# A change to a kernel

A Trainium2 kernel in raw Bass. Each change is traced through the code before it is run; then its result is given, and at the end why.

## The inputs

From the reference program:

~~~python
D_MODEL = 1024
BATCH = 1
SEQ = 512
DEPTH = 1
CHUNK = 64
N_MEM = 256
EPS = 1e-6
NEG_INF = -1e30
N_NORMS = 6
BRANCH_DIM = D_MODEL // 2
N_BRANCH = 3
HEAD_DIM = 64
A_Q_HEADS = BRANCH_DIM // HEAD_DIM
A_KV_HEADS = 2
A_GROUP = A_Q_HEADS // A_KV_HEADS
A_Q_DIM = A_Q_HEADS * HEAD_DIM
A_KV_DIM = A_KV_HEADS * HEAD_DIM
WINDOW = 128
WINDOW_CHUNKS = WINDOW // CHUNK
ATT_BLOCK = 128
SGU_CHUNK = 128
SGU_GROUPS = 4
SGU_DIM = BRANCH_DIM
SGU_GROUP_DIM = SGU_DIM // SGU_GROUPS
POOL_WINDOWS = (2, 4, 8, 16)
POOL_GROUPS = 4
POOL_DIM = BRANCH_DIM
POOL_GROUP_DIM = POOL_DIM // POOL_GROUPS
IN_SIZES = (A_Q_DIM, A_KV_DIM, A_KV_DIM, SGU_DIM, SGU_DIM, POOL_DIM, N_BRANCH * D_MODEL)
IN_DIM = A_Q_DIM + 2 * A_KV_DIM + 2 * SGU_DIM + POOL_DIM + N_BRANCH * D_MODEL
MEM_HEADS = 4
MEM_HEAD_DIM = 128
MEM_DIM = MEM_HEADS * MEM_HEAD_DIM
D_FF = 4 * D_MODEL
MLA_HEADS = 8
MLA_Q_RANK = 384
MLA_KV_RANK = 256
MLA_NOPE_DIM = 64
MLA_ROPE_DIM = 32
MLA_V_DIM = 64
FOX_HEADS = 8
def setup_inputs(seed=0):
    out = dict(first_inputs(seed))
    for name, value in second_inputs(seed + 1).items():
        if name != "x":
            out[name + "_2"] = value
    return out
def setup_inputs(seed=0):
    import zlib
    import numpy as np
    out = dict(_drawn_inputs(seed))
    spreads = {}
    factors = {'attn_sinks': 8.0,
     'b_ada_2': 8.0,
     'norm1_g_2': 8.0,
     'mla_qa_g_2': 8.0,
     'mla_kva_g_2': 8.0,
     'w_uq_2': 4.902,
     'mla_q_g_2': 8.0,
     'mla_k_g_2': 8.0,
     'fox_q_g_2': 8.0,
     'fox_k_g_2': 8.0,
     'b_f_2': 4.184,
     'norm2_g_2': 8.0}
    for name, (base, spread) in spreads.items():
        noise = np.random.default_rng([zlib.crc32(name.encode()), seed]).standard_normal(out[name].shape)
        drawn = base * np.exp(spread * noise) if base else spread * noise
        out[name] = __import__('jax').numpy.asarray(drawn.astype(out[name].dtype))
    for name, factor in factors.items():
        out[name] = (out[name] * factor).astype(out[name].dtype)
    return out
~~~

## The kernel

This version passes the check below. Parts that the changes do not touch are left out, as marked.

~~~python
import math
from contextlib import ExitStack
import numpy as np
import concourse.bass as bass
from concourse import mybir
F32 = mybir.dt.float32
U32 = mybir.dt.uint32
I32 = mybir.dt.int32
ALU = mybir.AluOpType
ACT = mybir.ActivationFunctionType
AX_X = mybir.AxisListType.X
P = 128
SEQ = 512
NT = SEQ // P
HALVES = 2
TH = NT // HALVES
W = TH * P
D = 1024
KB = D // P
N_MEM = 256
EPS = 1e-6
FAR = 1e30
FF_BLOCKS = 32
CH = 1024
RING = 5
ADA_RING = 8
TOPK = 16
HEADS = 8
N_KEYS = 128
QK = 96
FQK = 66
ROPE_HALF = 16
POOL_PAD = 16
CW = W + POOL_PAD
ROWS_PER_TILE = HEADS * TOPK
HALF_ROWS = TH * ROWS_PER_TILE
N_ROWS_ALL = NT * ROWS_PER_TILE
U_BUFS = 8
V_BUFS = 8
PH = 2
PAIR = PH * TOPK
PAIRS = HEADS // PH
GT = P // TOPK
V_LAG = PAIR + 8
V_HELD = 24
HELD_FROM = 8
CG = 32
N_CG = P // CG
PER_HEAD = TOPK // N_CG
PER_PAIR = PH * PER_HEAD
WIDE = N_CG * P
V_ALONE = N_ROWS_ALL - V_LAG
def v_place(n):
    m = n - V_ALONE
    if m < 0:
        return 0, n % V_BUFS, n // V_BUFS
    k = m % (U_BUFS + V_BUFS)
    if k < U_BUFS:
        return 1, k, N_ROWS_ALL // U_BUFS + m // (U_BUFS + V_BUFS)
    return 0, k - U_BUFS, V_ALONE // V_BUFS + m // (U_BUFS + V_BUFS)
def group_of(n):
    return PER_HEAD * (n % N_CG) + n % TOPK // N_CG
COLS = {}
# ... lines 64 to 68 left out
N_COLS = _at
ROWS = {}
# ... lines 71 to 74 left out
N_ROWS = _at
CST = {"ident": slice(0, 128), "mask_band": slice(128, 384), "mask_causal": slice(384, 896),
       "inv_freq": slice(896, 912), "iota": slice(912, 944), "tri": slice(944, 1072), "nibble": slice(1072, 1104),
       "place": slice(1104, 1112), "group": slice(1112, 1128)}
N_CST = 1128
STREAM = (("sgu_v", 4), ("pool_c", 4), ("sgu_u", 4), ("v_attn", 1), ("q_attn", 4), ("k_attn", 1),
# ... lines 81 to 83 left out
N_CHUNKS = sum(n for _, n in STREAM)
FIRST_CHUNK = {}
# ... lines 86 to 89 left out
ORDER = [list(range(N_CHUNKS)),
         [c for c in range(N_CHUNKS) if not FIRST_CHUNK["kv_mem_k"] <= c < FIRST_CHUNK["q_mem"]]]
OUTS = (("ss0", 1), ("sgu_v", 2), ("ss_mem", 1), ("pool_c", 4), ("sgu_u", 4), ("v_attn", 2), ("q_attn", 4), ("k_attn", 1), ("sp", 4), ("pooled", 4),
# ... lines 93 to 96 left out
ONCE = ("ss0", "ss_mem", "kv_mem_k", "kv_mem_v", "mod_cols", "mod_rows", "ss_next")
LIN = [{}, {}]
# ... lines 99 to 106 left out
SQUARES = [{}, {}]
# ... lines 108 to 114 left out
ADDED = {key: n + 1 for n, key in enumerate(((0, "z1"), (0, "z2"), (0, "z3")))}
def ks_out(h, t):
    return (2 if h == 0 else 4 * h + 4 if h < HEADS - 1 else 4 * h + 2) + t
STAGES = ("norm0", "sgu", "qkv", "band", "sp", "branch0", "branch1", "branch2", "out", "norm1", "q_mem", "mem", "o_mem",
          "norm2", "up", "down", "norm3", "cq", "lat", "fox_qk", "turn", "mla", "fturn", "fox", "o2", "h2", "pq", "end")
MAGIC = 12582912.0
TWO_PI_A = 6.28125
TWO_PI_B = 0.0019350051879882812
TWO_PI_C = 2 * math.pi - TWO_PI_A - TWO_PI_B
class Steps:
    def __init__(self, eng, own):
        self.eng, self.own, self.count = eng, own, {}
    def __call__(self, ins, sem=None):
        sem = self.own if sem is None else sem
        n = self.count.get(sem.name, 0) + 1
        self.count[sem.name] = n
        ins.then_inc(sem, 1)
        self.eng.wait_ge(sem, n)
class Pace:
    HEAD, BOTH, TAIL, BEHIND = 2.6, 3.6, 1.9, 6.0
    def __init__(self):
        self.mark, self.lin = {}, []
    def at(self, hf, stage, part=0.0):
        a = self.mark[hf, stage]
        b = self.mark[hf, STAGES[STAGES.index(stage) + 1]] if stage != "end" else a
        return a + part * (b - a)
    def dot(self, n):
        if n >= HALF_ROWS:
            return math.inf
        first = self.mark[0, "pq"] + 12.0
        return first + self.HEAD * min(n, V_LAG) + self.BOTH * max(n - V_LAG, 0)
    def batch(self, b):
        i = N_CG * b + N_CG - 1
        if i >= HALF_ROWS - V_HELD:
            return math.inf
        last = HALF_ROWS - 1 - V_LAG
        return self.dot(V_LAG + min(i, last)) + max(i - last, 0) * self.TAIL + self.BEHIND
class Between:
    def __init__(self, work):
        self.work, self.next = work, next(work)
    def until(self, now):
        while self.next is not None and self.next <= now:
            self.next = next(self.work, None)
    def rest(self):
        while self.next is not None:
            self.next = next(self.work, None)
# ... lines 161 to 164 left out
    for hf in range(HALVES):
# ... lines 166 to 193 left out
def build(nc, T, out):
    plan = attention_plan()
    pace = Pace()
    with ExitStack() as ctx:
        def sb(name, shape, dt=F32):
            return ctx.enter_context(nc.sbuf_tensor(name, shape, dt))
        def sem(name):
            return ctx.enter_context(nc.semaphore(name))
# ... lines 202 to 205 left out
        def region(lo, *shape):
            n = int(np.prod(shape))
            v = main[:, lo:lo + n]
            if len(shape) == 2:
                return v.rearrange("p (a b) -> p a b", a=shape[0])
            if len(shape) == 3:
                return v.rearrange("p (a b c) -> p a b c", a=shape[0], b=shape[1])
            return v
# ... lines 214 to 290 left out
        at = [0]
        def sm(n):
            at[0] += n
            return small[:, at[0] - n:at[0]]
# ... lines 295 to 319 left out
        def h2_of(t):
            return h2_a[:, t, :] if t < TH else h2_b[:, t - TH, :]
        def row_of(hf, s):
            return mod[:, 2 + s, :] if hf == 0 else rows_b[:, s, :]
        kT_d = nc.dram_tensor("kT_d", (QK, HEADS, W), F32).ap()
        fkT_d = nc.dram_tensor("fkT_d", (FQK, HEADS, W), F32).ap()
        v_mla_d = nc.dram_tensor("v_mla_d", (P, TH, 512), F32).ap()
        v_fox_d = nc.dram_tensor("v_fox_d", (P, TH, 512), F32).ap()
        kmT_d = nc.dram_tensor("kmT_d", (P, 4, N_MEM), F32).ap()
        vm_d = nc.dram_tensor("vm_d", (P, 2, 512), F32).ap()
        rows_d = nc.dram_tensor("rows_d", (1, 3 * D), F32).ap()
        x2_d = nc.dram_tensor("x2_d", (P, TH, D), F32).ap()
        psum = [ctx.enter_context(nc.psum_tensor(f"bank{i}", [P, 512], F32)) for i in range(8)]
# ... lines 333 to 345 left out
        S = {n: sem(n) for n in names}
# ... lines 347 to 352 left out
        def _(sp):
            w = T["w_stream"]
            done = [0]
            def weights(hf, first, last):
                for c in ORDER[hf]:
                    if first <= c < last:
                        n = done[0]
                        if n >= RING:
                            sp.wait_ge(S["w_used"], n - RING + 1)
                        sp.dma_start(ring[:, n % RING, :], w[c]).then_inc(w_landed[n % RING], 16)
                        done[0] += 1
            sp.dma_start(cols[:, :], T["cols"]).then_inc(S["cols_in"], 16)
            o2, pq = FIRST_CHUNK["o2"], FIRST_CHUNK["pq"]
            for hf in range(HALVES):
                if hf == 0:
                    weights(0, 0, o2 + RING - 1)
                else:
# ... lines 370 to 385 left out
                    sp.wait_ge(S["kv_saved"], 32)
                    mla = plan[1, "mla"]["units"]
                    for h in range(HEADS):
                        sp.wait_ge(S["s_ready"], mla[HEADS + h]["u"] + 1)
                        sp.dma_start(kT[0:FQK, h, 0:W], fkT_d[:, h, :]).then_inc(S["fox_back"], 16)
                    sp.wait_ge(S["av_done"], plan[1, "mla"]["end"])
                    sp.dma_start(v_mla[:, 0:TH, :], v_fox_d).then_inc(S["vfox_back"], 16)
                sp.wait_ge(S["av_done"], plan[hf, "fox"]["end"])
                if hf == 0:
                    sp.wait_ge(S["mla_saved"], 32)
# ... lines 396 to 411 left out
            sp.dma_start(x_back, x2_d).then_inc(S["x2_back"], 16)
            for t in range(NT):
                sp.wait_ge(S["y_ready"], t + 1)
                sp.dma_start(out[t * P:(t + 1) * P, :], x_back[:, t, :] if t < TH else x_tok[:, t - TH, :]).then_inc(S["stored"], 16)
            sp.wait_ge(S["stored"], 16 * NT)
        @block.gpsimd
        def _(gp):
# ... lines 419 to 440 left out
            def gather(rows_buf, table, slot, where, landed):
                gp.indirect_dma_start(rows_buf[:, slot, :], None, table,
                                      bass.IndirectOffsetOnAxis(ap=where, axis=0)).then_inc(landed[slot], 16)
            def gather_u(n):
                t, j = n // ROWS_PER_TILE, n % ROWS_PER_TILE
                if j % TOPK == 0:
                    gp.wait_ge(S["routed"], n // TOPK + 1)
                if n == 0:
                    gp.wait_ge(S["h2_ready"], TH)
                    gp.wait_ge(S["rows_saved"], 16)
                if n >= U_BUFS:
                    gp.wait_ge(S["u_used"], n - U_BUFS + 1)
                gather(u_rows, T["peer_u"], n % U_BUFS, idx[:, t % 2, j:j + 1], u_landed)
            def gather_v(n):
                k, col = n // PAIR, n % PAIR // TOPK * TOPK + group_of(n)
                if n % PAIR == 0:
                    gp.wait_ge(S["idxT_ready"], k + 1)
                alone = n - V_ALONE
                if 0 <= alone < U_BUFS:
                    gp.wait_ge(S["u_used"], N_ROWS_ALL - U_BUFS + alone + 1)
                elif alone >= 0:
                    gp.wait_ge(S["v_used"], (n - U_BUFS - V_BUFS) // N_CG + 1)
                elif n >= V_BUFS:
                    gp.wait_ge(S["v_used"], (n - V_BUFS) // N_CG + 1)
                second, slot, _ = v_place(n)
                gather((v_rows, u_rows)[second], T["peer_v"], slot, idx_v[:, k % 4, col:col + 1], (v_landed, u_landed)[second])
            for hf in range(HALVES):
                n0 = hf * HALF_ROWS
                for m in range(HALF_ROWS):
                    gather_u(n0 + m)
                    for first, lag, count in ((n0 - V_HELD, HELD_FROM, V_HELD if hf else 0), (n0, V_LAG, HALF_ROWS)):
                        i = m - lag
                        if 0 <= i < count and i % N_CG == N_CG - 1:
                            for s in range(N_CG):
                                gather_v(first + i - (N_CG - 1) + s)
                for n in range(HALF_ROWS - V_LAG, HALF_ROWS - (0 if hf else V_HELD)):
                    gather_v(n0 + n)
        @block.tensor
        def _(pe):
            chunk = [0]
            release = [0]
            lin = [0]
            clock = [0.0]
            experts_now = [None]
            mm = pe.matmul
            EARLY, LATE, FIRST = 4.0, 5.0, 4.0
            def tick(us):
                clock[0] += us
                if experts_now[0] is not None:
                    experts_now[0].until(clock[0] - LATE)
            def fill():
                if experts_now[0] is not None:
                    experts_now[0].until(clock[0] + EARLY)
            def mmw(o, lhsT, rhs, **kw):
                ins = pe.matmul(o, lhsT, rhs, **kw)
                if release[0]:
                    ins.then_inc(S["w_used"], release[0])
                    release[0] = 0
                return ins
            def take():
                c = chunk[0]
                chunk[0] += 1
                pe.wait_ge(w_landed[c % RING], 16 * (c // RING + 1))
                return ring[:, c % RING, :]
            def bank():
                n = lin[0] - 3
                if n > 0:
                    pe.wait_ge(S["lin_evacuated"], n)
                lin[0] += 1
                return psum[(lin[0] - 1) % 4]
            def results(ins, n=1):
                ins.then_inc(S["lin_ready"], n)
                pace.lin += [clock[0]] * n
            def linear_fm(src, n_chunks, kb=KB, first_wait=None):
                for c in range(n_chunks):
                    w = take()
                    for m in range(KB // kb):
                        b = bank()
                        for k in range(kb):
                            if first_wait is not None and c == 0 and m == 0:
                                first_wait(k)
                            last = mmw(b[:, 0:W], w[:, (m * kb + k) * P:(m * kb + k + 1) * P], src[:, k, :],
# ... lines 523 to 539 left out
            def linear_tok(src, n_chunks, width, kb=KB, first_wait=None):
                banks = [bank() for _ in range(TH)]
                results(tok_chunks(banks, src, 0, n_chunks, n_chunks, width, kb, first_wait), TH)
            norms = [0]
            sq_seen = [0]
            def sums_of_added(hf, name):
                b = bank()
                for k in (0, KB - 1):
                    pe.wait_ge(S["sq_ready"], SQUARES[hf][name] + KB)
                    if k == 0:
                        pe.wait_ge(S["sq_added"], ADDED[hf, name])
                    for t in range(TH):
                        last = mm(b[:, t:t + 1], sqT[:, k, t * P:(t + 1) * P], ones[:, 0:1],
                                  start=k == 0 and t == 0, stop=k == KB - 1, skip_group_check=True)
                sq_seen[0] += KB
                results(last)
            def sums(nb, first=0, sq=sqT, b=None):
                b = bank() if b is None else b
                for k in range(nb):
                    sq_seen[0] += 1
                    pe.wait_ge(S["sq_ready"], sq_seen[0])
                    for t in range(TH):
                        last = mm(b[:, t:t + 1], sq[:, first + k, t * P:(t + 1) * P], ones[:, 0:1],
                                  start=k == 0 and t == 0, stop=k == nb - 1, skip_group_check=True)
                results(last)
            def spread():
                norms[0] += 1
                fill()
                pe.wait_ge(S["diag_ready"], norms[0])
                mm(rbc, ones[:, :], diag[:, :, :], start=True, stop=True).then_inc(S["rbc_ready"], 1)
            def norm(added=None):
                if added in ADDED:
                    sums_of_added(*added)
                else:
                    sums(KB)
                spread()
                clock[0] += 8.0
                fill()
            h_seen = [0]
            def h_block(k):
                pe.wait_ge(S["h_ready"], h_seen[0] + k + 1)
            def attend(hf, kind, each, q_of, k_of, v_of):
# ... lines 582 to 584 left out
                def turned_room(r):
                    if r >= 2:
                        pe.wait_ge(S["pt_copied"], r - 1)
                for i in range(n + 6):
# ... lines 589 to 605 left out
                    if 3 <= i <= n + 2:
                        x = units[i - 3]
                        u, g = x["u"], x["g"]
                        pe.wait_ge(S["pt_copied"], x["r"] + 1)
                        if x["h"] == 0 and g >= 1:
                            pe.wait_ge(S["o_normed"], g)
                        for j, kb_ in enumerate(x["blocks"]):
# ... lines 613 to 624 left out
            def turn_idx(k):
                pe.wait_ge(S["e_ready"], k + 1)
                if k >= 1:
                    pe.wait_ge(S["wide_ready"], PH * k)
                for h in range(PH):
                    last = mm(turn_bank[:, h * TOPK:(h + 1) * TOPK], placed_e[:, h * P:(h + 1) * P], cst[:, CST["group"]],
                              start=True, stop=True)
                last.then_inc(S["idx_turned"], 1)
            def turn_w(k):
                pe.wait_ge(S["w_ready"], k + 1)
                pe.wait_ge(S["idxT_ready"], k + 1)
                for h in range(PH):
                    last = pe.transpose(turn_bank[:, (h + 1) * P:(h + 2) * P], placed_w[:, h * P:(h + 1) * P], ident)
                last.then_inc(S["w_turned"], 1)
            def combine(b):
                for s in range(N_CG):
                    second, slot, before = v_place(N_CG * b + s)
                    pe.wait_ge((v_landed, u_landed)[second][slot], 16 * (before + 1))
                h, i = divmod(b, PER_HEAD)
                t, q = divmod(b, CG)
                if i == 0:
                    pe.wait_ge(S["wide_ready"], h + 1)
                if q == 0 and t >= 1:
                    pe.wait_ge(S["y_freed"], t)
                for half in range(2):
                    for s in range(N_CG):
                        lo = h % PH * WIDE + i * P + s * CG
                        second, slot, _ = v_place(N_CG * b + s)
                        last = mm(y_bank[half][s * CG:(s + 1) * CG, :], w_wide[:, lo:lo + CG],
                                  (v_rows, u_rows)[second][:, slot, half * 512:(half + 1) * 512],
                                  start=q == 0, stop=q == CG - 1, skip_group_check=True)
                last.then_inc(S["v_used"], 1)
            def experts():
                for k in range(NT * PAIRS):
                    b = PER_PAIR * k
                    if k == 0:
                        yield pace.dot(8)
                        turn_idx(0)
                        yield pace.batch(0) - 8.0
                        turn_w(0)
                    for q in range(PER_PAIR):
                        ends_half = (k + 1) % (TH * PAIRS) == 0
                        if q == (4 if ends_half else 1) and k + 1 < NT * PAIRS:
                            yield math.inf if ends_half else pace.batch(b + q) - 1.0
                            turn_idx(k + 1)
                        if q == PER_PAIR - 1 and k + 1 < NT * PAIRS:
                            yield pace.batch(b + q) - 1.0
                            turn_w(k + 1)
                        yield pace.batch(b + q) + (FIRST if (b + q) % CG == 0 else 0.0)
                        combine(b + q)
            def dense(hf):
                def mark(stage):
                    pace.mark[hf, stage] = clock[0]
                mark("norm0")
                mark("sgu")
                if hf == 0:
                    def x0_block(k):
                        pe.wait_ge(S["x0_ready"], k + 1)
                    b_sums, banks = bank(), [bank() for _ in range(TH)]
                    tok_chunks(banks, x0T, 0, 2, 4, 512, first_wait=x0_block)
                    pe.wait_ge(S["ones_ready"], 2)
                    sums(KB, b=b_sums)
# ... lines 687 to 700 left out
                h_seen[0] += KB
                mark("band")
                pe.wait_ge(S["q_zero"], hf + 1)
                if hf:
                    pe.wait_ge(S["prev_ready"], 1)
                attend(hf, "band", 2.0,
                       lambda x: q1T[:, x["h"], x["tl"] * P:(x["tl"] + 1) * P],
                       lambda x, k0, nk: k1T[:, k0:k0 + nk],
                       lambda x, b: v1[:, b, x["h"] // 4 * 64:x["h"] // 4 * 64 + 64])
                mark("sp")
# ... lines 711 to 743 left out
                h_seen[0] += KB
                mark("mem")
                if hf:
                    pe.wait_ge(S["mem_back"], 32)
                attend(hf, "mem", 2.2,
                       lambda x: qmT[:, x["h"], x["tl"] * P:(x["tl"] + 1) * P],
                       lambda x, k0, nk: kmT[:, x["h"], 0:nk],
                       lambda x, b: vm[:, b, x["h"] * P:(x["h"] + 1) * P])
                mark("o_mem")
# ... lines 753 to 777 left out
                for m in range(KB):
                    b = bank()
                    for q in range(4):
                        w = take()
                        for k in range(KB):
                            last = mmw(b[:, 0:W], w[:, k * P:(k + 1) * P], hid[:, q * KB + k, :],
                                       start=q == 0 and k == 0, stop=q == 3 and k == KB - 1)
                        release[0] += 1
                        tick(3.55)
# ... lines 787 to 801 left out
                mark("lat")
                def linear_latent(first, nb, width):
                    ws = []
                    for half in range(2):
# ... lines 806 to 830 left out
                def heads_fm(src, width):
                    for j in range(HEADS // 2):
                        b = bank()
                        for q in range(2):
                            for t in range(TH):
                                last = pe.transpose(b[0:width, (q * TH + t) * P:(q * TH + t + 1) * P], src[:, t, 2 * j + q, :], ident)
                        results(last)
                    tick(6.0)
# ... lines 839 to 896 left out
                if hf == 0:
                    experts_now[0] = Between(experts())
                pe.wait_ge(S["lin_evacuated"], LIN[hf]["pq"])
                pe.wait_ge(S["sub_in"], 16 * (hf + 1))
                def key_scores(h):
                    pe.wait_ge(S["lin_evacuated"], LIN[hf]["pq"] + ((2, 6)[h] if h < 2 else 4 * h))
                    for t in range(TH):
                        b = bank()
                        for p in range(2):
                            last = mm(b[:, p * P:(p + 1) * P], qpT[:, (2 * h + p) % KB, t * P:(t + 1) * P],
                                      sub_keys[:, 2 * h + p, :], start=True, stop=True)
                        results(last)
                    tick(1.0)
# ... lines 910 to 918 left out
            for hf in range(HALVES):
                dense(hf)
            experts_now[0].rest()
        @block.scalar
        def _(ac):
            lin = [0]
            def ready(n=1, between=True):
                lin[0] += n
                if between:
                    experts_now.until(pace.lin[lin[0] - 1])
                ac.wait_ge(S["lin_ready"], lin[0])
                return psum[(lin[0] - 1) % 4]
            def evac(dst, func=ACT.Copy, width=512, rows_=P, src=None, **kw):
                b = ready()
                s = b[0:rows_, 0:width] if src is None else src(b)
                ac.activation(dst, s, func, **kw).then_inc(S["lin_evacuated"], 1)
            def squares(src_of, nb, wait=None, sq=sqT):
                for k in range(nb):
                    if wait is not None:
                        wait(k)
                    ac.activation(sq[:, k, :], src_of(k), ACT.Square).then_inc(S["sq_ready"], 1)
            norms = [0]
            def norm_std(width, std=std):
                norms[0] += 1
                b = ready(between=False)
                if norms[0] > 1:
                    ac.wait_ge(S["diag_ready"], norms[0] - 1)
                ac.activation(std, b[:, 0:TH], ACT.Sqrt, scale=1.0 / width, bias=eps[:, 0:1]).then_inc(S["lin_evacuated"], 1)
            def attend(hf, kind, dst):
                units, ends = plan[hf, kind]["units"], plan[hf, kind]["ends"]
                n = len(units)
                for i in range(n + 6):
                    until(hf, kind, i / (n + 6))
                    if i < n:
# ... lines 953 to 958 left out
                        ac.activation(probs[:, u % 3, 0:nk], s_bank[u % 2][:, 0:nk], ACT.Exp, scale=-1.0,
                                      bias=neg_m[:, pr, x["h"]:x["h"] + 1],
                                      accum_out=row_sum[:, pr, x["h"]:x["h"] + 1]).then_inc(S["p_ready"], 1)
                        if kind == "band" and x["last"]:
                            ac.wait_ge(S["sink_arg"], x["t"] + 1)
                            ac.activation(sink_e[:, pr, :], sink_e[:, pr, :], ACT.Exp).then_inc(S["sink_exp"], 1)
# ... lines 965 to 977 left out
            def gate_exp(k):
                ac.wait_ge(S["gate_arg"], k + 1)
                g = gate_w[:, k % 2, :]
                ac.activation(g, g, ACT.Exp).then_inc(S["gate_exp"], 1)
            def gelu(k):
                ac.wait_ge(S["u_used"], PAIR * (k + 1))
                ac.activation(dots[:, k % 2, :], dots[:, k % 2, :], ACT.Gelu_apprx_tanh).then_inc(S["gl_ready"], 1)
            def widen(h):
                k = h // PH
                ac.wait_ge(S["w_turned"], k + 1)
                if h == 0:
                    ac.wait_ge(S["wide_zero"], 1)
                if h >= PH:
                    ac.wait_ge(S["v_used"], PER_HEAD * (h - PH + 1))
                lo, at_ = h % PH * WIDE, (1 + h % PH) * P
                step = P + GT
                ac.activation(w_wide[:, lo:lo + PER_HEAD * step].rearrange("p (i w) -> p i w", i=PER_HEAD)[:, :, 0:P]
                              .rearrange("p i (s c) -> p i s c", s=N_CG)[:, :, :, 0:GT],
                              turn_bank[:, at_:at_ + P].rearrange("p (s i a) -> p i s a", s=N_CG, i=PER_HEAD),
                              ACT.Copy).then_inc(S["wide_ready"], 1)
            def experts():
                for k in range(NT * PAIRS):
                    b = PER_PAIR * k
                    yield pace.dot(PAIR * k + 20)
                    gate_exp(k)
                    yield pace.dot(PAIR * k + PAIR - 1) + 3.0
                    gelu(k)
                    yield pace.batch(b - 1) if b % (TH * CG) else pace.batch(b) - 6.0
                    widen(PH * k)
                    yield pace.batch(b) - 2.0
                    widen(PH * k + 1)
            experts_now = Between(experts())
            def until(hf, stage, part=0.0):
                if hf:
                    experts_now.until(pace.at(hf, stage, part))
            def dense(hf):
                if hf == 0:
                    ac.dma_start(xT, T["xT"][0]).then_inc(S["x_in"], 16)
                    ac.dma_start(cst[:, :], T["cst"]).then_inc(S["consts_in"], 16)
                    ac.wait_ge(S["x_in"], 16)
                    squares(lambda k: xT[:, k, :], KB)
                    ac.wait_ge(S["ones_ready"], 2)
                    norm_std(D)
# ... lines 1021 to 1027 left out
                for t in range(TH):
                    evac(vS[:, t, :], ACT.Gelu_apprx_tanh, **(dict(scale=rstd[:, t:t + 1]) if hf == 0 else {}))
                if hf == 0:
                    norm_std(D)
# ... lines 1032 to 1048 left out
                evac(k1T[:, P:], width=W)
                until(hf, "band")
                attend(hf, "band", yaT)
                for g in range(4):
                    evac(spT[:, g, :], width=W)
# ... lines 1054 to 1066 left out
                def z_evac(k):
                    b = ready()
                    ac.activation(sqT[:, k, :], b[:, 0:W], ACT.Square).then_inc(S["sq_ready"], 1)
                    ac.activation(zT[:, k, :], b[:, 0:W], ACT.Copy).then_inc(S["lin_evacuated"], 1)
                def residual_squares(k):
                    squares(lambda b: xT[:, b, :], KB, wait=lambda b: ac.wait_ge(S["x_ready"], KB * (3 * hf + k) + b + 1))
# ... lines 1073 to 1089 left out
                for j in range(4):
                    evac(qmT[:, j, :], width=W, scale=-1.0 / math.sqrt(128))
                attend(hf, "mem", ymT)
                for k in range(KB):
                    until(hf, "o_mem", k / KB)
# ... lines 1095 to 1137 left out
                def tok_squares(n, src, width):
                    if n >= 1:
                        ac.wait_ge(S["tok_ss"], 4 * hf + n)
                    ac.wait_ge(S["lin_evacuated"], lin[0])
                    ac.activation(sq_tok[:, 0:TH * HEADS * width].rearrange("p (a d) -> p a d", d=width), src, ACT.Square)\
                      .then_inc(S["tok_std"], 1)
                def tok_std(n, width):
                    ac.wait_ge(S["tok_ss"], 4 * hf + n + 1)
                    ac.activation(r_tok, ss_tok, ACT.Sqrt, scale=1.0 / width, bias=eps[:, 0:1]).then_inc(S["tok_std"], 1)
# ... lines 1147 to 1172 left out
                def heads_fm(dst, width, cut):
                    for j in range(HEADS // 2):
                        evac(dst[0:width, 2 * j:2 * j + 2, cut], src=lambda b: b[0:width, :].rearrange("p (a b) -> p a b", a=2))
# ... lines 1176 to 1219 left out
                def key_scores(h):
                    for t in range(TH):
                        evac(score_of[TH * hf + t][:, 2 * h * P:2 * (h + 1) * P], width=2 * P)
# ... lines 1223 to 1236 left out
        def _(ve):
            st = Steps(ve, S["dve_own"])
            norms = [0]
            def evacuated(n):
                experts_now.until(pace.lin[n - 1])
                ve.wait_ge(S["lin_evacuated"], n)
            def spread(sums_out, std=std, rstd=rstd):
                norms[0] += 1
                ve.wait_ge(S["lin_evacuated"], sums_out + 1)
                st(ve.reciprocal(rstd, std))
                st(ve.tensor_tensor(diag[:, :, :], ident.unsqueeze(1).to_broadcast([P, TH, P]),
                                    rstd.unsqueeze(2).to_broadcast([P, TH, P]), ALU.mult), S["diag_ready"])
                ve.wait_ge(S["rbc_ready"], norms[0])
            def scale_blocks(dst, src, gain, nb, sem_):
                for k in range(nb):
                    st(ve.scalar_tensor_tensor(dst[:, k, :], src[:, k, :], gain[:, k:k + 1], rbc, ALU.mult, ALU.mult), sem_)
            def add_squares(hf, name):
                for k in range(KB - 1):
                    ve.wait_ge(S["sq_ready"], SQUARES[hf][name] + k + 1)
                    if k:
                        st(ve.tensor_tensor(sqT[:, 0, :], sqT[:, 0, :], sqT[:, k, :], ALU.add),
                           S["sq_added"] if k == KB - 2 else None)
            def residual(gain, sums_out):
                spread(sums_out)
                for k in range(KB):
                    st(ve.scalar_tensor_tensor(zT[:, k, :], zT[:, k, :], gain[:, k:k + 1], rbc, ALU.mult, ALU.mult))
                    st(ve.tensor_tensor(xT[:, k, :], xT[:, k, :], zT[:, k, :], ALU.add), S["x_ready"])
            ada_done = [0]
            def ada_to(n):
                while ada_done[0] < n:
                    ada(ada_done[0])
                    ada_done[0] += 1
            def ada(a):
                s = a % 6
                if a == 0:
                    ve.wait_ge(S["ada_b_in"], 16)
                if s == 0:
                    st(ve.tensor_copy(c_now, silu_c[:, a // 6:a // 6 + 1]))
                ve.wait_ge(ada_landed[a % ADA_RING], 16 * (a // ADA_RING + 1))
                st(ve.scalar_tensor_tensor(mod[:, s, :], ada_ring[:, a % ADA_RING, :], c_now[:, 0:1], mod[:, s, :],
                                           ALU.mult, ALU.add), S["ada_used"])
            def attend(hf, kind):
# ... lines 1279 to 1282 left out
                for i in range(n + 5):
                    until(hf, kind, i / (n + 6))
                    if i < n:
# ... lines 1286 to 1291 left out
                        causal = cst[:, CST["mask_causal"]][:, SEQ - nk:]
                        if kind == "band":
                            st(ve.tensor_tensor_reduce(out=s[:, 0:nk], in0=s[:, 0:nk], in1=cst[:, CST["mask_band"]][:, 256 - nk:256],
                                                       scale=1.0, scalar=3.0e38, op0=ALU.add, op1=ALU.min, accum_out=mx[:, pr, h:h + 1]))
                            st(ve.tensor_tensor(low, mx[:, pr, h:h + 1], rows[:, ROWS["sinks"]][:, h:h + 1], ALU.min), S["neg_ready"])
                        elif kind == "mem":
                            st(ve.tensor_reduce(low, s[:, 0:nk], axis=AX_X, op=ALU.min), S["neg_ready"])
                        else:
                            st(ve.tensor_tensor_reduce(out=s[:, 0:nk], in0=s[:, 0:nk], in1=causal, scale=1.0, scalar=3.0e38,
                                                       op0=ALU.add, op1=ALU.min, accum_out=low), S["neg_ready"])
                        if x["last"] and kind == "band":
                            st(ve.tensor_tensor(sink_e[:, pr, :], neg_m[:, pr, :], rows[:, ROWS["sinks"]], ALU.subtract), S["sink_arg"])
                    if i in ends:
                        x = ends[i]
                        g, pr = x["g"], x["g"] % 2
                        ve.wait_ge(S["av_done"], x["u"] + 1)
                        if kind == "band":
                            ve.wait_ge(S["sink_exp"], x["t"] + 1)
                            st(ve.tensor_tensor(row_sum[:, pr, :], row_sum[:, pr, :], sink_e[:, pr, :], ALU.add))
# ... lines 1311 to 1316 left out
            def top16(vals, v_out, i_out):
                st(ve.max(v_out[:, 0:8], vals))
                st(ve.max_index(i_out[:, 0:8], v_out[:, 0:8], vals))
                st(ve.match_replace(vals, v_out[:, 0:8], vals, -3.0e38))
                st(ve.max(v_out[:, 8:16], vals))
                st(ve.max_index(i_out[:, 8:16], v_out[:, 8:16], vals))
            def route(n):
                t, h = n // HEADS, n % HEADS
                hf = t // TH
                hs = slice(h * TOPK, (h + 1) * TOPK)
                best = best_v[:, h % PH * TOPK:(h % PH + 1) * TOPK]
                ve.wait_ge(S["lin_evacuated"], LIN[hf]["pq"] + ks_out(h, t % TH) + 1)
                for p in range(2):
                    if p:
                        yield
                    k = 2 * h + p
                    top16(score_of[t][:, k * P:(k + 1) * P], top_v[:, p * TOPK:(p + 1) * TOPK], top_i[:, p * TOPK:(p + 1) * TOPK])
                yield
                c3 = cand[:, :].rearrange("p (i j) -> p i j", i=TOPK)
                st(ve.tensor_tensor(c3, top_v[:, 0:TOPK].unsqueeze(2).to_broadcast([P, TOPK, TOPK]),
                                    top_v[:, TOPK:].unsqueeze(1).to_broadcast([P, TOPK, TOPK]), ALU.add))
                st(ve.max(best[:, 0:8], cand[:, :]))
                st(ve.max_index(best_i[:, 0:8], best[:, 0:8], cand[:, :]))
                yield
                st(ve.match_replace(cand[:, :], best[:, 0:8], cand[:, :], -3.0e38))
                st(ve.max(best[:, 8:16], cand[:, :]))
                st(ve.max_index(best_i[:, 8:16], best[:, 8:16], cand[:, :]))
                yield
                st(ve.tensor_tensor(best_hi[:, :].rearrange("p (a k) -> p a k", a=2), best_i[:, :].unsqueeze(1).to_broadcast([P, 2, TOPK]),
                                    nibble.rearrange("p (a k) -> p a k", a=2), ALU.bitwise_and))
                oh = onehot[:, :].rearrange("p (a k i) -> p a k i", a=2, i=TOPK)
                def per_entry(v):
                    return v.rearrange("p (a i) -> p a i", a=2).unsqueeze(2).to_broadcast([P, 2, TOPK, TOPK])
                st(ve.tensor_tensor(oh, best_hi[:, :].rearrange("p (a k) -> p a k", a=2).unsqueeze(3).to_broadcast([P, 2, TOPK, TOPK]),
                                    per_entry(cst[:, CST["iota"]]), ALU.is_equal))
                st(ve.tensor_tensor(oh, oh, per_entry(top_i[:, :]), ALU.mult))
                yield
                st(ve.reduce_sum(e_f, onehot[:, :].rearrange("p (k i) -> p k i", i=TOPK), axis=AX_X))
                st(ve.scalar_tensor_tensor(idx[:, t % 2, hs], e_f[:, 0:TOPK], float(N_KEYS), e_f[:, TOPK:], ALU.mult, ALU.add), S["routed"])
            def place_each(v):
                return v.rearrange("p (h s) -> p h s", h=PH).unsqueeze(2).to_broadcast([P, PH, GT, TOPK])
            place_b = place.unsqueeze(1).unsqueeze(3).to_broadcast([P, PH, GT, TOPK])
            def spread_out(v):
                return v.rearrange("p (h a s) -> p h a s", h=PH, a=GT)
            def gather_lists(k):
                if k >= 1:
                    ve.wait_ge(S["idx_turned"], k)
                t, c = k // PAIRS, k % PAIRS * PAIR
                st(ve.tensor_tensor(spread_out(placed_e[:, :]), place_each(idx[:, t % 2, c:c + PAIR]), place_b, ALU.mult), S["e_ready"])
                b3 = best_v[:, :].rearrange("p (h s) -> p h s", h=PH)
                st(ve.tensor_tensor(gate_w[:, k % 2, :].rearrange("p (h s) -> p h s", h=PH), b3,
                                    b3[:, :, 0:1].to_broadcast([P, PH, TOPK]), ALU.subtract), S["gate_arg"])
            def turned_idx(k):
                ve.wait_ge(S["idx_turned"], k + 1)
                if k >= 4:
                    ve.wait_ge(S["v_used"], PER_PAIR * (k - 3))
                st(ve.tensor_copy(idx_v[:, k % 4, :], turn_bank[:, 0:PAIR]), S["idxT_ready"])
            def dot(n):
                t, j = n // ROWS_PER_TILE, n % PAIR
                ve.wait_ge(u_landed[n % U_BUFS], 16 * (n // U_BUFS + 1))
                st(ve.tensor_tensor_reduce(out=u_rows[:, n % U_BUFS, :], in0=u_rows[:, n % U_BUFS, :], in1=h2_of(t), scale=1.0,
                                           scalar=0.0, op0=ALU.mult, op1=ALU.add, accum_out=dots[:, n // PAIR % 2, j:j + 1]), S["u_used"])
            def weigh(k):
                ve.wait_ge(S["gate_exp"], k + 1)
                g3 = gate_w[:, k % 2, :].rearrange("p (h s) -> p h s", h=PH)
                st(ve.reduce_sum(gsum, g3, axis=AX_X))
                st(ve.reciprocal(gsum, gsum))
                st(ve.tensor_tensor(g3, g3, gsum.unsqueeze(2).to_broadcast([P, PH, TOPK]), ALU.mult))
                ve.wait_ge(S["gl_ready"], k + 1)
                st(ve.tensor_tensor(w_tok[:, :], dots[:, k % 2, :], gate_w[:, k % 2, :], ALU.mult))
                if k >= 1:
                    ve.wait_ge(S["w_turned"], k)
                st(ve.tensor_tensor(spread_out(placed_w[:, :]), place_each(w_tok[:, :]), place_b, ALU.mult), S["w_ready"])
            def finish(t):
                ve.wait_ge(S["v_used"], CG * (t + 1))
                for half in range(2):
                    hs = slice(half * 512, (half + 1) * 512)
                    st(ve.tensor_tensor(h2_of(t)[:, hs], y_bank[half][:, :], gate2[:, hs], ALU.mult),
                       S["y_freed"] if half else None)
            def add_back(t):
                if t < TH:
                    ve.wait_ge(S["x2_back"], 16)
                x = x_back[:, t, :] if t < TH else x_tok[:, t - TH, :]
                st(ve.tensor_tensor(x, x, h2_of(t), ALU.add), S["y_ready"])
            def experts():
                for hf in range(HALVES):
                    n0, r0, k0 = hf * HALF_ROWS, hf * TH * HEADS, hf * TH * PAIRS
                    yield pace.dot(n0) - 12.0
                    for r in (r0, r0 + 1):
                        for _ in route(r):
                            yield pace.dot(n0)
                    gather_lists(k0)
                    routing = None
                    for n in range(n0, n0 + HALF_ROWS):
                        k, j = n // PAIR, n % PAIR
                        yield pace.dot(n)
                        dot(n)
                        if j == 6 and k > k0:
                            weigh(k - 1)
                        if j % TOPK == 6 and n // TOPK + 2 < r0 + TH * HEADS:
                            routing = route(n // TOPK + 2)
                        if j % TOPK >= 6 and routing is not None:
                            yield pace.dot(n) + 1.3
                            next(routing, None)
                        if j == 24:
                            turned_idx(k)
                        if j == PAIR - 2 and k + 1 < k0 + TH * PAIRS:
                            for _ in routing:
                                pass
                            gather_lists(k + 1)
                        if hf and n == n0 + HELD_FROM + V_HELD + 10:
                            finish(1)
                            add_back(0)
                            add_back(1)
                        if n == n0 + ROWS_PER_TILE + V_LAG + 4:
                            finish(TH * hf)
                            if hf:
                                add_back(TH)
                    yield pace.dot(n0 + HALF_ROWS - 1) + 6.0
                    weigh(k0 + TH * PAIRS - 1)
                finish(3)
                add_back(3)
            experts_now = Between(experts())
            def until(hf, stage, part=0.0):
                if hf:
                    experts_now.until(pace.at(hf, stage, part))
            def dense(hf):
                lin = LIN[hf]
                def zero_q():
                    st(ve.memset(q1T[64:128, 0:4, :], 0.0))
                    st(ve.memset(q1T[0:64, 4:8, :], 0.0), S["q_zero"])
                if hf == 0:
                    ve.wait_ge(S["cols_in"], 16)
                    ve.wait_ge(S["x_in"], 16)
                    for k in range(KB):
                        st(ve.tensor_scalar(x0T[:, k, :], xT[:, k, :], cols[:, COLS["g0"]][:, k:k + 1], None, ALU.mult), S["x0_ready"])
                    ve.wait_ge(S["consts_in"], 16)
                    spread(lin["ss0"])
                    scale_blocks(hT, xT, cols[:, COLS["g0"]], KB, S["h_ready"])
                    ve.wait_ge(S["sig_c"], 1)
                    st(ve.tensor_tensor(silu_c, silu_c, cols[:, COLS["c"]], ALU.mult), S["silu_ready"])
# ... lines 1458 to 1508 left out
                if hf == 0:
                    ada_to(8)
                    ve.wait_ge(S["rows_in"], 16)
                    st(ve.tensor_scalar(rows[:, ROWS["sinks"]], rows[:, ROWS["sinks"]], -1.0, None, ALU.mult))
                attend(hf, "band")
                if hf == 0:
                    st(ve.tensor_copy(k_prev[:, :], k1T[:, TH * P:]))
# ... lines 1516 to 1541 left out
                if hf == 0:
                    ada_to(48)
                until(hf, "mem")
                attend(hf, "mem")
                if (hf, "z2") in ADDED:
                    add_squares(hf, "z2")
# ... lines 1548 to 1606 left out
                def head_norm(n, v, gain, dd, done=None):
                    ve.wait_ge(S["tok_std"], 8 * hf + 2 * n + 1)
                    st(ve.reduce_sum(ss_tok, sq_tok[:, 0:TH * HEADS * dd].rearrange("p (a d) -> p a d", d=dd), axis=AX_X), S["tok_ss"])
                    ve.wait_ge(S["tok_std"], 8 * hf + 2 * n + 2)
                    st(ve.reciprocal(r_tok, r_tok))
                    st(ve.tensor_tensor(v, v, r_tok.unsqueeze(2).to_broadcast([P, TH * HEADS, dd]), ALU.mult))
                    st(ve.tensor_tensor(v, v, rows[:, ROWS[gain]].unsqueeze(1).to_broadcast([P, TH * HEADS, dd]), ALU.mult), done)
# ... lines 1614 to 1616 left out
                    def times(dst, a, trig):
                        for t in range(TH):
                            tr = trig.rearrange("p (t d) -> p t d", t=NT)[:, TH * hf + t, :].unsqueeze(1).to_broadcast([P, HEADS, ROPE_HALF])
                            st(ve.tensor_tensor(dst[:, t, :, :], a[:, t, :, :], tr, ALU.mult))
# ... lines 1621 to 1651 left out
                def make_h2(t):
                    ve.wait_ge(S["h2_std"], TH * hf + t + 1)
                    st(ve.reciprocal(rstd[:, t:t + 1], rstd[:, t:t + 1]))
                    h2 = h2_of(TH * hf + t)
                    st(ve.scalar_tensor_tensor(h2, x_tok[:, t, :], rstd[:, t:t + 1], row_of(hf, 2), ALU.mult, ALU.mult))
                    st(ve.tensor_tensor(h2, h2, row_of(hf, 1), ALU.add), S["h2_ready"])
# ... lines 1658 to 1677 left out
def _chunks_fm(w, kb=KB):
    K, N = w.shape
    blocks = w.reshape(K // P, P, N // P, P).transpose(2, 1, 0, 3)
    blocks = blocks.reshape(N // P, P, K)
    if K <= CH:
        m = CH // K
        return blocks.reshape(N // P // m, m, P, K).transpose(0, 2, 1, 3).reshape(-1, P, CH)
    return blocks.reshape(N // P, P, K // CH, CH).transpose(0, 2, 1, 3).reshape(-1, P, CH)
def _chunks_tok(w, pad=0):
    K, N = w.shape
    per = CH // N
    if pad:
        a = w.reshape(K // P, P, N).transpose(1, 0, 2).reshape(1, P, K // P * N)
        return np.concatenate([a, np.zeros((1, P, CH - a.shape[2]), w.dtype)], axis=2)
    if N * (K // P) < CH or CH % N:
        a = w.reshape(K // P, P, N)
        return np.concatenate([a, np.zeros((K // P, P, CH - N), w.dtype)], axis=2) if N < CH else a
    return w.reshape(K // P // per, per, P, N).transpose(0, 2, 1, 3).reshape(-1, P, CH)
def lay_out(i):
# ... lines 1697 to 1728 left out
    band = np.where((kc <= qc) & (kc >= qc - 2), 0.0, FAR)
    causal = np.where(np.arange(SEQ)[None] <= r + SEQ - P, 0.0, FAR)
    inv_freq = (np.float32(10000.0) ** (-np.arange(0, 32, 2, dtype=np.float32) / np.float32(32))).astype(np.float32)
    cst = np.concatenate([np.eye(P), band, causal, np.tile(inv_freq, (P, 1)),
                          np.tile(np.concatenate([16 * np.arange(16), np.arange(16)]), (P, 1)),
# ... lines 1734 to 1736 left out
    cst[:, CST["nibble"]] = np.tile(np.repeat(np.array([240, 15], np.uint32), 16).view(np.float32), (P, 1))
# ... lines 1738 to 1751 left out
def kernel(**inputs):
    import concourse.bacc as bacc
    from concourse.bass_utils import run_bass_kernel_spmd
    nc = bacc.Bacc("TRN2", target_bir_lowering=False, num_devices=1)
    arrays = lay_out(inputs)
    T = {n: nc.dram_tensor("in_" + n, a.shape, mybir.dt.from_np(a.dtype), kind="ExternalInput").ap() for n, a in arrays.items()}
    out = nc.dram_tensor("out", (SEQ, D), F32, kind="ExternalOutput").ap()
    build(nc, T, out)
    r = run_bass_kernel_spmd(nc, [{"in_" + n: a for n, a in arrays.items()}], core_ids=[0])
    return np.asarray(r.results[0]["out"]).reshape(1, SEQ, D)
~~~

## The check

Each version is built for the chip and then run in the instruction-level simulator with its race detector on. The run must end, and the outputs must be finite and agree with the reference within bounds. A version can fail by a data race, a semaphore race, a deadlock, NaN or inf, wrong values, a read of memory that it has not written, or a refusal by the build. The simulator fills memory that was never written with NaN and refuses most reads of bytes that still belong to an earlier tile.

## Change 1, to the kernel above

~~~diff
--- before.py
+++ after.py
@@ -665,10 +665,10 @@
                     for q in range(PER_PAIR):
                         ends_half = (k + 1) % (TH * PAIRS) == 0
                         if q == (4 if ends_half else 1) and k + 1 < NT * PAIRS:
-                            yield math.inf if ends_half else pace.batch(b + q) - 1.0
+                            yield math.inf if ends_half else pace.batch(b + q) + EARLY - 1.0
                             turn_idx(k + 1)
-                        if q == PER_PAIR - 1 and k + 1 < NT * PAIRS:
-                            yield pace.batch(b + q) - 1.0
+                        if q == PER_PAIR - 2 and k + 1 < NT * PAIRS:
+                            yield pace.batch(b + q) + 2.0
                             turn_w(k + 1)
                         yield pace.batch(b + q) + (FIRST if (b + q) % CG == 0 else 0.0)
                         combine(b + q)
@@ -1350,7 +1350,6 @@
                 st(ve.tensor_tensor(oh, best_hi[:, :].rearrange("p (a k) -> p a k", a=2).unsqueeze(3).to_broadcast([P, 2, TOPK, TOPK]),
                                     per_entry(cst[:, CST["iota"]]), ALU.is_equal))
                 st(ve.tensor_tensor(oh, oh, per_entry(top_i[:, :]), ALU.mult))
-                yield
                 st(ve.reduce_sum(e_f, onehot[:, :].rearrange("p (k i) -> p k i", i=TOPK), axis=AX_X))
                 st(ve.scalar_tensor_tensor(idx[:, t % 2, hs], e_f[:, 0:TOPK], float(N_KEYS), e_f[:, TOPK:], ALU.mult, ALU.add), S["routed"])
             def place_each(v):
@@ -1411,7 +1410,7 @@
                         k, j = n // PAIR, n % PAIR
                         yield pace.dot(n)
                         dot(n)
-                        if j == 6 and k > k0:
+                        if j == 2 and k > k0:
                             weigh(k - 1)
                         if j % TOPK == 6 and n // TOPK + 2 < r0 + TH * HEADS:
                             routing = route(n // TOPK + 2)
@@ -1437,9 +1436,10 @@
                 finish(3)
                 add_back(3)
             experts_now = Between(experts())
+            BEHIND = dict.fromkeys(("band", "mem", "lat", "fox_qk", "turn", "mla", "fturn", "fox"), 10.0)
             def until(hf, stage, part=0.0):
                 if hf:
-                    experts_now.until(pace.at(hf, stage, part))
+                    experts_now.until(pace.at(hf, stage, part) - BEHIND.get(stage, 0.0))
             def dense(hf):
                 lin = LIN[hf]
                 def zero_q():
~~~

### Trace

1. The hunks in order.
   - PE `experts`: `turn_idx(k + 1)` goes from `batch(b + q) - 1.0` to `+ EARLY - 1.0`. `turn_w(k + 1)` goes from q = 7 to q = 6 at `+ 2.0`. Touched: `turn_bank`, `idx_turned`, `w_turned`.
   - DVE `route`: one `yield` removed before the `e_f` sum and the `idx` write (`routed`).
   - DVE `experts`: `weigh(k - 1)` goes from j = 6 to j = 2. Touched: `gate_w`, `dots`, `placed_w`, `w_ready`.
   - DVE `until`: experts are emitted 10 us later in eight stages.

2. Constants: N_CG = 4, PER_HEAD = 4, PER_PAIR = 8, PAIR = 32, V_LAG = 40, HALF_ROWS = 256, PAIRS = 4. All yields only place instructions in a queue; the semaphores carry the ordering.

3. Does `turn_w(k+1)` at q = 6 overwrite `turn_bank` columns 128:384 while ScalarE still reads them? `combine` at q = 4 has i = 0 and h = 2k+1, so it waits `wide_ready` 2k+2, which counts both widens of pair k. q = 6 follows q = 4. The `idxT_ready` k+2 wait orders the DVE read of the same bank. No collision here.

4. Can `turn_w(k+1)` wait on work that needs combines 6 or 7? It needs `weigh(k+1)`, now after dot 32k+66. Pool places before that gather_u the V gathers up to i = 32k+23, which wait `v_used` (32k+15)//4+1 = 8k+4. Combines through q = 5 give 8k+6. For k = 0: 4 needed, 6 given.

5. Half boundary, k = 7, b = 56: `turn_w(8)` needs dot 256+34 = 290. Pool issues the held rows 232..255 at m = 11..31. Row 255 waits `v_used` (247)//4+1 = 62. Combines 0..61 are complete at q = 6, exactly 62. Lag-40 gathers start at m = 43, past 34. `finish(1)`, which needs 64, sits at n = 298, after `weigh(8)`. The count closes with nothing spare.

6. Last pair: k = 14 calls `turn_w(15)`, whose `weigh(15)` follows the dot loop. The remaining lag gathers up to row 511-40 = 471 are required at most before the last gather_u. For row 471, alone = 471-472 = -1, so it waits (463)//4+1 = 116 combines. q = 6 of k = 14 has 118. This closes too.

7. `weigh(k-1)` at j = 2 reads `dots` slot (k-1)%2 after `gl_ready` k. The current dots write slot k%2. `gelu(k-1)` waits `u_used` 32k, already met by dot 32k-1. `gather_lists(k+1)` rewrites that `gate_w` slot only at j = 30. `placed_w` is rewritten after `w_turned`. No race.

8. `route` now has five segments. `next` runs for j%16 = 6..15, ten calls, so each route finishes before the next starts, and j = 30 drains the second before `gather_lists`. Every operation goes through `st`, which waits for the previous one.

9. Placement of `turn_idx`: batch(8k+1) lies at dot(32k+47)+6, so the new y is dot(32k+47)+9 and a tick places it about +14. DVE consumes it in `turned_idx(k+1)` at dot(32k+56), which is +32.4. The gap remains.

10. Does the 10 us delay invert a dependency? `gelu(k)` is placed on ScalarE at dot(32k+31)+3, while DVE now emits that dot in the named stages only at dot+10. ScalarE may stall 7 us of schedule ahead. In `attend`, `s_bank[u % 2]` suggests DVE can lead ScalarE by about two units, about 4.4 us at 2.2. If a gelu falls inside band or mem, a cycle is possible. Gelu times are 115.2 us apart, so band and mem may lie between them. The durations depend on left-out ticks, and the attend waits are partly left out, so no cycle is established.

11. The same question for PE in `fill`: `turn_w` has y = dot(32k+67)+8, so a fill reaches it at +4, while a delayed `weigh` comes at +6.4. The printed fills sit in norms; the norm stages are not in `BEHIND`. A fill in the lines left out could meet this. A tick places it at +13, after +6.4.

12. Weighing: no race or semaphore miscount appears. The riskiest access is `turn_w(k + 1)` into `turn_bank`, closed by `pe.wait_ge(S["wide_ready"], h + 1)` at q = 4, with `v_used` 62 closing the boundary. A deadlock from step 10 stays possible, not shown. The forecast is a pass with limited confidence.

Verdict before the run: it passes the check (chance of passing: 60 in 100).

### Result

The version deadlocked.

~~~text
DeadlockException: Deadlock detected!
simulate(): machine quiescent with 24 timeline(s) still parked — deadlock:
  Core 0: ACT waits for DVE, DVE waits for PE, PE waits for ACT.
  Core 0: ACT is stuck at I-14069 (Activation, kernel.py:984): u_used (Sem179) is 223 and must be >= 224. DVE I-20272 (ISA, kernel.py:1376) would add 1, but comes 4 instructions after I-17982, where DVE is stuck; 288 more instructions would add to it.
  Core 0: DVE is stuck at I-17982 (CustomDveAnt, kernel.py:1300): s_ready (Sem150) is 89 and must be >= 90. PE I-10579 (Matmult, kernel.py:595) would add 1, but comes 3 instructions after I-10575, where PE is stuck; 22 more instructions would add to it.
  Core 0: PE is stuck at I-10575 (Matmult, ke
~~~

## Trying a fix

Step 10 found this cycle. ACT at line 984 is `gelu(6)`, needing `u_used` 224 (PAIR * 7). DVE's missing dot is queued behind `attend`, which needs `s_ready` 90; PE waits for ACT, its line cut off. The repair must keep `BEHIND` below gelu's `+ 3.0`, in every stage.

~~~diff
--- before.py
+++ after.py
@@ -1437,5 +1437,5 @@
                 add_back(3)
             experts_now = Between(experts())
-            BEHIND = dict.fromkeys(("band", "mem", "lat", "fox_qk", "turn", "mla", "fturn", "fox"), 10.0)
+            BEHIND = dict.fromkeys(("band", "mem", "lat", "fox_qk", "turn", "mla", "fturn", "fox"), 2.0)
             def until(hf, stage, part=0.0):
                 if hf:
~~~

ScalarE places `gelu(k)` 3.0 after its last dot; DVE now places that dot at most 2.0 late, so at equal dense positions the dot precedes the gelu, and the lead inside `attend` adds room. All eight stages keep a delay. The margin falls from 3.0 to 1.0, and left-out stages may align ScalarE and DVE less closely. The moved `weigh` and `turn_w` still come after their producers, so a pass is likelier than a second cycle. Chance of passing: 77 in 100.

The patched version passed the check.

The run confirms that this deadlock is gone; the patched version was not run on a chip. The patch cures the fault, because `dot` is queued before its `gelu` again at equal positions. It gives up 8 of the 10 us of added delay and keeps the other hunks. Placing `gelu` later than `+ 3.0` was another place to mend. No run tested a hunk alone. Two sentences of the try go too far. Step 10 raised the hazard but did not find this cycle: VectorE's stuck line 1300 is the `causal` branch of `attend`, so the stage is mla or fox, and step 10 named only band and mem. A `BEHIND` below 3.0 keeps each dot ahead of its `gelu` at equal dense positions, but no run shows that it must be that small, since the lead inside `attend` can absorb some delay. How large that lead is rests partly on lines left out.

## Why change 1 failed

The rule that decides the case is the code's order plus the Trainium skill's PSUM page, which calls the ScalarE and VectorE queues strict FIFO. Before the change both engines read `pace.at` without an offset, so `gelu`'s own offset kept each dot ahead of it. Queue order is fixed at build, and that margin rests on the `Pace` model. A chip would hang on the same waits; not run.

The trace in hindsight. Step 10 went wrong. It found the pair and the right 7 us, then closed with "no cycle is established". It looked only at "band or mem", although the diff's dictionary also lists "mla" and "fox", and its own figures already spoke against closing: 7 us exceeds the 4.4 us it allowed for two units. Gelus recur every 115.2 us, and the dictionary covers all four attention stages, so a gelu had more places to fall than the two that step 10 named. The printed lines already pointed to the cycle: the `Exp` takes `neg_m`, VectorE makes it, and the two score banks suggest a bound on VectorE's lead over ScalarE, though PE's wait for a free bank is in lines left out.

Step 11 compared `turn_w` with the delayed `weigh`, but left the case of a fill in the lines left out open. Step 12 named `turn_w` as the riskiest access and so ranked the real fault below a closed one.

The counts recheck: 62 in step 5, 116 against 118 in step 6, five segments in step 8. The patched version keeps the lines behind these counts, and it passed.

To carry over. When a change delays one engine's queued work by a model time, compare each cross-engine consumer's placement with the new one in every stage listed. If the consumer now comes first by more than the double-buffered work between can absorb, strict FIFO queues can deadlock.
